# A change to a kernel

A Trainium2 kernel in Tile for eight cores. Each change is traced through the code before it is run; then its result is given, and at the end why.

## The inputs

From the reference program:

~~~python
D_MODEL = 1024
BATCH = 1
SEQ = 512
DEPTH = 2
DEC_BATCH = 1
DEC_SEQ = 512
PAST_LEN = 128
MLA_HEADS = 8
MLA_NOPE = 64
MLA_ROPE = 32
MLA_V = 64
Q_LORA = 256
KV_LORA = 128
ROPE_THETA = 10000.0
Q_BLOCK = 128
GDN_HEADS = 8
GDN_DK = 64
GDN_DV = 64
CONV_WIDTH = 3
CHUNK = 64
D_FF = -(-8 * D_MODEL // (3 * 256)) * 256
NORM_EPS = 1e-6
MIX_WIDTH = MLA_HEADS * MLA_V + GDN_HEADS * GDN_DV
QKV_CH = GDN_HEADS * (2 * GDN_DK + GDN_DV)
IN_SPLITS = (Q_LORA, KV_LORA, MLA_ROPE, QKV_CH, GDN_HEADS * GDN_DV, 2 * GDN_HEADS, 2 * GDN_HEADS)
IN_COLS = sum(IN_SPLITS)
IN_SPLIT_POINTS = tuple(int(v) for v in np.cumsum(IN_SPLITS)[:-1])
kernel_name = "hymba_mla_gdn_bidir_encoder"
_drawn_inputs = setup_float32
def setup_float32(seed: int = 0) -> dict:
    key = jax.random.key(0)
    ks = jax.random.split(key, 20)
    f32 = jnp.float32
    def w(k, shape, fan_in):
        return jax.random.normal(k, shape, f32) * (fan_in ** -0.5)
    def gain(k, shape):
        return 1.0 + 0.02 * jax.random.normal(k, shape, f32)
    dt = jnp.exp(jax.random.uniform(ks[12], (DEPTH, 2, GDN_HEADS), f32, math.log(1e-3), math.log(1e-1)))
    return {
        "x_prompt": jax.random.normal(ks[0], (BATCH, SEQ, D_MODEL), f32),
        "x_sample": jax.random.normal(ks[1], (DEC_BATCH, DEC_SEQ, D_MODEL), f32),
        "norm_attn": gain(ks[2], (DEPTH, D_MODEL)),
        "w_in": w(ks[3], (DEPTH, D_MODEL, IN_COLS), D_MODEL),
        "q_norm": gain(ks[4], (DEPTH, Q_LORA)),
        "w_q_up": w(ks[5], (DEPTH, Q_LORA, MLA_HEADS * (MLA_NOPE + MLA_ROPE)), Q_LORA),
        "kv_norm": gain(ks[6], (DEPTH, KV_LORA)),
        "w_kv_up": w(ks[7], (DEPTH, KV_LORA, MLA_HEADS * (MLA_NOPE + MLA_V)), KV_LORA),
        "conv_w": w(ks[8], (DEPTH, CONV_WIDTH, QKV_CH), CONV_WIDTH),
        "a_log": jnp.log(jax.random.uniform(ks[9], (DEPTH, 2, GDN_HEADS), f32, 1.0, 16.0)),
        "dt_bias": dt + jnp.log(-jnp.expm1(-dt)),
        "gdn_norm": gain(ks[10], (DEPTH, GDN_DV)),
        "w_out": w(ks[11], (DEPTH, MIX_WIDTH, D_MODEL), MIX_WIDTH),
        "norm_ffn": gain(ks[13], (DEPTH, D_MODEL)),
        "w_gate": w(ks[14], (DEPTH, D_MODEL, D_FF), D_MODEL),
        "w_up": w(ks[15], (DEPTH, D_MODEL, D_FF), D_MODEL),
        "w_down": w(ks[16], (DEPTH, D_FF, D_MODEL), D_FF),
        "norm_final": gain(ks[17], (D_MODEL,)),
    }
def setup_float32(seed=0):
    import zlib
    import numpy as np
    out = dict(_drawn_inputs(seed))
    spreads = {}
    factors = {'q_norm': 8.0, 'kv_norm': 8.0, 'gdn_norm': 3.859, 'norm_ffn': 2.701, 'norm_final': 2.867}
    for name, (base, spread) in spreads.items():
        noise = np.random.default_rng([zlib.crc32(name.encode()), seed]).standard_normal(out[name].shape)
        drawn = base * np.exp(spread * noise) if base else spread * noise
        out[name] = __import__('jax').numpy.asarray(drawn.astype(out[name].dtype))
    for name, factor in factors.items():
        out[name] = (out[name] * factor).astype(out[name].dtype)
    return out
def setup_inputs():
    return {k: jnp.asarray(v).astype(jnp.bfloat16) for k, v in setup_float32(0).items()}
~~~

## The kernel

This version passes the check below. Parts that the changes do not touch are left out, as marked.

~~~python
import numpy as np
import concourse.bass as bass
from concourse import mybir
bf = mybir.dt.bfloat16
hf = mybir.dt.float16
f32 = mybir.dt.float32
A = mybir.AluOpType
AF = mybir.ActivationFunctionType
AX = mybir.AxisListType
G8 = [list(range(8))]
EPS = 1e-6
FFN_COLS = 256
NFG = 2816 // FFN_COLS
NRING = 9
SET_EXP = "natural_log_exp_and_others"
SET_SILU = "silu_and_others"
def input_shard_spec():
    ax = ("core_a", "core_b", "hbm")
    return {"x_prompt": (None, ax, None), "x_sample": (None, ax, None)}
def _constants():
    c = {}
    p = np.arange(128)
    i64 = np.arange(64)
    t = p % 64
    blk = (p[:, None] // 64 == p[None, :] // 64)
    c["ident"] = np.eye(128)
    c["i2"] = (t[:, None] == i64[None, :]).astype(np.float64)
    c["ones2"] = blk.astype(np.float64)
    for d in range(2):
        valid = (i64[None, :] >= t[:, None]) if d == 0 else (i64[None, :] <= t[:, None])
        c[f"neg{d}"] = np.where(valid, 0.0, -60000.0)
        for lv in range(6):
            s = 1 << lv
            j, i = t[:, None], i64[None, :]
            same = (i // (2 * s)) == (j // (2 * s))
            if d == 0:
                m = same & ((i // s) % 2 == 1) & ((j // s) % 2 == 0)
# ... lines 38 to 49 stand in the diff
    inv = (np.float32(10000.0) ** (-np.arange(0, 32, 2, dtype=np.float32) / np.float32(32))).astype(np.float32)
# ... lines 51 to 76 stand in the diff
            return pp.tile([128, 512], f32, name="b", tag=tag)
        def mm(out, lhsT, rhs, start, stop):
            return PE.matmul(out, lhsT, rhs, start=start, stop=stop)
        NOSYNC = mybir.DependencyInfo(mybir.DependencyClass.NoSync, mybir.DependencyReason.DATA)
        tab = {"cur": None, "users": []}
        def ins_of(i):
            return getattr(i, "ins", i)
        def act(out, in_, fn, **kw):
            i = ins_of(S.activation(out, in_, fn, **kw))
            if fn in (AF.Exp, AF.Ln, AF.Silu):
                if tab["cur"] is not None:
                    tc.add_manual_dep(i, tab["cur"].name, NOSYNC, reason="act table")
                tab["users"].append(i)
            return i
        def table(name, after=()):
            i = ins_of(S.preload_act_table_set(name))
            for u in tab["users"] + list(after) + ([tab["cur"]] if tab["cur"] is not None else []):
                tc.add_manual_dep(i, u.name, NOSYNC, reason="act table")
            tab["cur"], tab["users"] = i, []
        x = cp.tile([128, 1024], f32, name="x")
# ... lines 97 to 109 stand in the diff
            return wp.tile([128, 4096], bf, name="wr", tag="wr", bufs=NRING)
        def load_pair(win, base):
            res = []
            for hg in range(2):
                t = ring()[:].rearrange("p (c a n) -> p c a n", c=8, a=2)
                for a in range(2):
                    o_ = base + a * 512 + hg * 256
# ... lines 117 to 126 stand in the diff
        V.memset(cc[:, 2:3], float(np.log(0.125)))
        V.memset(cc[:, 3:4], 0.0)
        bEPS, bONE, bQ, bZ = cc[:, 0:1], cc[:, 1:2], cc[:, 2:3], cc[:, 3:4]
        snd1 = cp.tile([128, 8, 264], hf, name="snd1")
        snd2 = cp.tile([128, 8, 576], hf, name="snd2")
        ysend = cp.tile([128, 8, 128], hf, name="ysend")
        P.memset(snd2[96:128, :, 0:512], 0.0)
        V.tensor_copy(x[:], xin[:])
        W = [dict() for _ in range(2)]
# ... lines 136 to 142 stand in the diff
            w["vz"] = load_pair(win, 1440)
            w["lat"] = ring()[:, 0:3328].rearrange("p (c n) -> p c n", c=8)
            nc.sync.dma_start(out=w["lat"], in_=win[:, :, 0:416])
            up = ring()
            w["qu"] = up[:, 0:1536].rearrange("p (c n) -> p c n", c=2)
# ... lines 148 to 183 stand in the diff
            act(junk[:], x[:], AF.Square, scale=1.0 / 32.0, accum_out=ss[:, 0:1])
            act(ss[:, 1:2], ss[:, 0:1], AF.Ln, bias=bEPS)
            act(ss[:, 2:3], ss[:, 1:2], AF.Exp, scale=-0.5)
# ... lines 187 to 198 left out
            return hT, xn, ss[:, 2:3]
        def chunked(ap3, r):
# ... lines 201 to 213 stand in the diff
            E32 = ap.tile([128, 32], f32, name="E32", tag="E32")
            act(E32[:], N32[:], AF.Exp)
            act(E32[:], E32[:], AF.Ln, bias=bONE)
            V.scalar_tensor_tensor(N32[:], X32[:], 0.0, E32[:], A.max, A.add)
# ... lines 218 to 224 stand in the diff
            V.tensor_copy(snd1[:, :, 256:260], gsend[:])
            V.tensor_tensor(snd1[:, :, 260:264], gsend[:], snd1[:, :, 256:260], A.subtract)
            for bi, nm in enumerate(("qk", "vz")):
                for hg in range(2):
                    pq = psum()
# ... lines 230 to 235 left out
                    dst = snd1[:, hg * 4:hg * 4 + 4, bi * 128:bi * 128 + 128]
                    src = pq[:].rearrange("p (h t) -> p h t", h=4)
                    if hg == 0:
                        S.copy(dst, src)
                    else:
                        V.tensor_copy(dst, src)
            rc1 = ap.tile([128, 8, 264], hf, name="rc1", tag="rc1")
            with tc.collective(replica_groups=G8, shared_outs=[rc1[:]], sems=1) as co:
                inc = co.remote_dma_broadcast_einops(rc1[:], snd1[:], remote_sem=co.sems[0], rearrange="R p S f -> S p R f")
                co.wait_inc(co.sems[0], inc, acquire=[rc1[:]])
            xnf = ap.tile([128, 1024], f32, name="xnf", tag="rp", bufs=2)
# ... lines 247 to 253 stand in the diff
            S.copy(hTl[:], ptl[:])
            plat = psum()
            for i, t_ in enumerate((hT, hTl)):
# ... lines 257 to 259 left out
            junk = ap.tile([128, 1024], hf, name="junk", tag="junk")
            act(junk[:, 0:256], plat[:, 0:256], AF.Square, scale=1.0 / 16.0, accum_out=s2[:, 0:1])
            act(junk[:, 256:384], plat[:, 256:384], AF.Square, scale=float(128.0 ** -0.5), accum_out=s2[:, 1:2])
            act(s2[:, 2:4], s2[:, 0:2], AF.Ln, bias=bEPS)
            act(s2[:, 4:6], s2[:, 2:4], AF.Exp, scale=-0.5)
            lnf = ap.tile([128, 384], f32, name="lnf", tag="lnf")
            ln = ap.tile([128, 2, 384], hf, name="ln", tag="ln")
            for i, (a, b) in enumerate(((0, 256), (256, 384))):
                V.scalar_tensor_tensor(lnf[:, a:b], plat[:, a:b], s2[:, 4 + i:5 + i], w["lg"][:, a:b], A.mult, A.mult)
            S.copy(ln[:, 0, :], lnf[:])
            V.tensor_tensor(ln[:, 1, :], lnf[:], ln[:, 0, :], A.subtract)
            plt_ = pp.tile([128, 8, 128], hf, name="plt", tag="b")
            for i in range(2):
                for c in range(3):
# ... lines 274 to 331 stand in the diff
                co.wait_inc(co.sems[0], inc, acquire=[yr[:]])
            wo = w["wo"]
            po = [psum(), psum()]
            for n in range(2):
                for h in range(8):
# ... lines 337 to 343 stand in the diff
            return t[:].rearrange("p r i -> p (r i)")
        def pr(t):
            return t[:].rearrange("p (r i) -> p r i", r=8)
        HS = (slice(0, 64), slice(64, 128))
        def small(out_t, lhs_fn, rhs_fn, start=True, stop=True, n=64):
# ... lines 349 to 355 stand in the diff
            ac = {}
            for nm, row, off, blk in (("k", 64, 0, 0), ("q", 0, 0, 0), ("v", 0, 128, 1), ("z", 64, 128, 1)):
                pc = psum()
                pcv = pr(pc)
                rs = slice(row, row + 64)
# ... lines 361 to 369 stand in the diff
                    mm(pcv[HS[s], 0:7, 63:64], cd[rs, blk, 2, :], rc1[rs, 1:8, o0:o0 + 1], False, True)
                a_ = t1("a" + nm)
# ... lines 372 to 377 stand in the diff
                V.tensor_tensor(sq[:], ac[nm][:], ac[nm][:], A.mult)
                pss = psum()
                mm(pss[:], ones2, fl(sq), True, True)
                lg = ap.tile([128, 512], f32, name="lgs", tag="lgs", bufs=3)
                act(lg[:], pss[:], AF.Ln, bias=bEPS)
                rs_ = t1("rs", 2)
                act(fl(rs_), lg[:], AF.Exp, scale=-0.5, bias=(bQ if nm == "q" else bZ))
                n_ = t1("n" + nm)
                V.tensor_tensor(n_[:], ac[nm][:], rs_[:], A.mult)
# ... lines 387 to 393 stand in the diff
            small(pkt, lambda s, r: kn[HS[s], r, :], lambda s, r: i2[HS[s], :])
            small(pvt, lambda s, r: ac["v"][HS[s], r, :], lambda s, r: i2[HS[s], :])
            small(pkk, lambda s, r: kn[HS[s], r, :], lambda s, r: kn[HS[s], r, :])
# ... lines 397 to 400 left out
            S.copy(fl(kk), pkk[:])
            V.tensor_copy(fl(qk), pqk[:])
            gh, gx = rc1[:, :, 256:260], rc1[:, :, 260:264]
# ... lines 404 to 411 stand in the diff
            nb_ = ap.tile([128, 16], f32, name="nb", tag="nb")
            V.scalar_tensor_tensor(nb_[:], ex[:, 3, :], -1.0, ex[:, 0, :], A.mult, A.mult)
# ... lines 414 to 432 left out
            for d in range(2):
# ... lines 434 to 441 left out
                LS = []
                for lv in range(6):
                    L_ = t1(f"LS{d}{lv}")
                    (P if lv >= 3 else V).tensor_tensor(
                        L_[:], M[:], B(f"m{1 - d}{lv}").unsqueeze(1).to_broadcast([128, 8, 64]), A.mult)
                    LS.append(L_)
                D[d].update(LS=LS)
            for d in range(2):
                pd, pe_ = psum(), psum()
                gsum(pe_, d, "incp", True)
                eg = t1(f"eg{d}")
                act(fl(eg), pe_[:], AF.Exp)
                mm(pr(pd), ident, rep8(B(f"neg{d}")), True, False)
                gsum(pd, d, "incp", False)
                radd(pd, d, 0, True)
                dec = t1(f"dec{d}")
                act(fl(dec), pd[:], AF.Exp)
                D[d].update(eg=eg, AT=dec)
            def xd(a, d, n=64):
                return ex[:, a, d * 8:d * 8 + 8].unsqueeze(2).to_broadcast([128, 8, n])
            for d in range(2):
# ... lines 463 to 465 left out
                XT = t1(f"XT{d}", 2)
                V.tensor_tensor(XT[:], i2r, pr(p1), A.subtract)
                X = t1(f"X{d}", 2)
                V.tensor_tensor(X[:], i2r, q["LS"][0][:], A.subtract)
                q["X"], q["XT"] = X, XT
            for lv in range(1, 6):
                for d in range(2):
                    q = D[d]
                    X, XT, L_ = q["X"], q["XT"], q["LS"][lv]
# ... lines 475 to 483 left out
                    if lv < 5:
                        px = psum()
                        small(px, lambda s, r: ZT[HS[s], r, :], lambda s, r: X[HS[s], r, :])
                        Xn = t1(f"X{d}", 2)
# ... lines 488 to 494 stand in the diff
                rhs = ap.tile([128, 8, 128], hf, name="rhs", tag=f"rhs{d}")
                P.tensor_tensor(rhs[:, :, 0:64], vtok[:], xd(3, d), A.mult)
                P.tensor_tensor(rhs[:, :, 64:128], ktok[:], nb_[:, d * 8:d * 8 + 8].unsqueeze(2).to_broadcast([128, 8, 64]), A.mult)
# ... lines 498 to 503 left out
                V.tensor_tensor(qg[:], qn[:], q["eg"][:], A.mult)
# ... lines 505 to 544 left out
            po = psum()
            for r in range(8):
                for s in range(2):
                    out = po[HS[s], r * 64:r * 64 + 64]
                    seq = []
                    for d in range(2):
                        q = D[d]
                        seq.append((q["U"][HS[s], r, :], q["AT"][HS[s], r, :]))
                        if r != (0 if d == 0 else 7):
                            seq.append((q["ST"][HS[s], r, :], q["QT"][HS[s], r, :]))
                    for n_, (a_, b_) in enumerate(seq):
                        mm(out, a_, b_, n_ == 0, n_ == len(seq) - 1)
            osq = t1("sq", 2)
            act(fl(osq), po[:], AF.Square)
            oz = t1("oz")
            V.tensor_tensor(oz[:], pr(po), zs[:], A.mult)
            pss = psum()
            mm(pss[:], ones2, fl(osq), True, True)
            lg = ap.tile([128, 512], f32, name="lgs", tag="lgs", bufs=3)
            act(lg[:], pss[:], AF.Ln, scale=1.0 / 64.0, bias=bEPS)
            rs_ = t1("rs", 2)
            act(fl(rs_), lg[:], AF.Exp, scale=-0.5)
            for s in range(2):
                V.tensor_tensor(ysend[64:128, :, s * 64:s * 64 + 64], oz[HS[s]], rs_[HS[s]], A.mult)
# ... lines 569 to 620 stand in the diff
            table(SET_SILU)
            ff = ap.tile([128, 22, 128], hf, name="ff", tag="rc2")
            for g in range(NFG):
                t = w["gu"][g]
                pg = psum()
                for i in range(2):
                    for f in range(2):
                        for c in range(8):
                            mm(pg[:, (i * 2 + f) * 128:(i * 2 + f) * 128 + 128], t[:, i, c, f * 128:f * 128 + 128], hT[:, c, :], c == 0, c == 7)
                sg = ap.tile([128, 256], hf, name="sg", tag="sg", bufs=3)
                act(sg[:], pg[:, 0:256], AF.Silu)
                V.tensor_tensor(ff[:, 2 * g:2 * g + 2, :].rearrange("p f t -> p (f t)"), pg[:, 256:512], sg[:], A.mult)
            po = [psum(), psum()]
            for k in range(22):
                for n in range(2):
                    mm(po[n][:], ff[:, k, :], w["wd"][k // 4][:, k % 4, n * 512:n * 512 + 512], k == 0, k == 21)
# ... lines 637 to 654 stand in the diff
        junk = ap.tile([128, 1024], hf, name="junk", tag="junk")
# ... lines 656 to 664 stand in the diff
                    for n in range(2)]
            for n in range(2):
                co.wait_inc(co.sems[n], incs[n], acquire=[gas[n]])
# ... lines 668 to 671 left out
~~~

## The check

Each version is built for the chip and then run in the instruction-level simulator with its race detector on. The run must end, and the outputs must be finite and agree with the reference within bounds. A version can fail by a data race, a semaphore race, a deadlock, NaN or inf, wrong values, a read of memory that it has not written, or a refusal by the build. The simulator fills memory that was never written with NaN and refuses most reads of bytes that still belong to an earlier tile. Tile gives a tile its slot at its first write; tiles of one tag take their slots in the order in which the code first writes them, while other ready work may be reordered; a deadlock over slots is found when the kernel is built.

## Change 1, to the kernel above

~~~diff
--- before.py
+++ after.py
@@ -38,12 +38,10 @@
             else:
                 m = same & ((i // s) % 2 == 0) & ((j // s) % 2 == 1)
             c[f"m{d}{lv}"] = m.astype(np.float64)
-    cf = {}
-    cf["onesf"] = blk.astype(np.float64)
     for d in range(2):
         a, b = t[:, None], t[None, :]
-        cf[f"str{d}"] = (blk & ((a > b) if d == 0 else (a < b))).astype(np.float64)
-        cf[f"inc{d}"] = (blk & ((a <= b) if d == 0 else (a >= b))).astype(np.float64)
+        c[f"str{d}"] = (blk & ((a > b) if d == 0 else (a < b))).astype(np.float64)
+        c[f"inc{d}"] = (blk & ((a <= b) if d == 0 else (a >= b))).astype(np.float64)
         c[f"incp{d}"] = ((t[:, None] <= i64[None, :]) if d == 0 else (t[:, None] >= i64[None, :])).astype(np.float64)
         c[f"incn{d}"] = -c[f"incp{d}"]
     pos = np.arange(512, dtype=np.float32)
@@ -51,26 +49,20 @@
     ang = pos[:, None] * inv[None, :]
     cos, sin = np.cos(ang), np.sin(ang)
     rope = np.concatenate([cos, cos, -sin, sin], 1).astype(np.float32).reshape(8, 64, 64)
-    return c, cf, rope
+    return c, rope
 def kernel(tc, ins, outs):
     nc = tc.nc
     PE, V, S, P = nc.tensor, nc.vector, nc.scalar, nc.gpsimd
-    cb, cf, rope = _constants()
-    offb, offf = {}, {}
+    cb, rope = _constants()
+    offb = {}
     o = 0
     for k, v in cb.items():
         offb[k] = (o, o + v.shape[1])
         o += v.shape[1]
     nb = o
-    o = 0
-    for k, v in cf.items():
-        offf[k] = (o, o + v.shape[1])
-        o += v.shape[1]
-    nf = o
     cb_d = nc.inline_tensor(np.concatenate(list(cb.values()), 1).astype(np.float16), name="cbf")
-    cf_d = nc.inline_tensor(np.concatenate(list(cf.values()), 1).astype(np.float32), name="cff")
     rope_d = nc.inline_tensor(rope, name="ropetab")
-    pid = nc.sync.partition_id()
+    pid = nc.gpsimd.partition_id()
     with tc.sbuf_pool(name="cst", bufs=1) as cp, tc.sbuf_pool(name="wts", bufs=1) as wp, \
             tc.sbuf_pool(name="act", bufs=1) as ap, tc.psum_pool(name="ps", bufs=4) as pp:
         def psum(tag="b"):
@@ -97,13 +89,16 @@
         xin = ap.tile([128, 1024], bf, name="xin", tag="xn")
         nc.sync.dma_start(out=xin[0:64, :], in_=ins["x_prompt"][0])
         nc.scalar.dma_start(out=xin[64:128, :], in_=ins["x_sample"][0])
+        gaf = cp.tile([128, 2, 2, 1024], bf, name="gaf")
+        nc.scalar.dma_start(out=gaf[:, 0, 0, :], in_=ins["norm_attn"][0].unsqueeze(0).to_broadcast([128, 1024]))
         CB = cp.tile([128, nb], hf, name="CB")
-        CF = cp.tile([128, nf], f32, name="CF")
         nc.scalar.dma_start(out=CB[:], in_=cb_d[:, :])
+        table(SET_EXP)
+        def sync_after(dma, to):
+            tc.add_manual_dep(ins_of(dma), ins_of(to).name,
+                              mybir.DependencyInfo(mybir.DependencyClass.Sync, mybir.DependencyReason.DATA), reason="gate")
         def B(k):
             return CB[:, offb[k][0]:offb[k][1]]
-        def F(k):
-            return CF[:, offf[k][0]:offf[k][1]]
         ident, i2, ones2 = B("ident"), B("i2"), B("ones2")
         i2r = i2.unsqueeze(1).to_broadcast([128, 8, 64])
         def ring():
@@ -117,10 +112,6 @@
                     nc.sync.dma_start(out=t[:, :, a, :], in_=win[:, :, o_:o_ + 256])
                 res.append(t)
             return res
-        def bcast_row(eng, src_ap, n, name, tag, bufs=1):
-            t = cp.tile([128, n], bf, name=name, tag=tag, bufs=bufs)
-            eng.dma_start(out=t[:], in_=src_ap.unsqueeze(0).to_broadcast([128, n]))
-            return t
         cc = cp.tile([128, 8], f32, name="cc")
         V.memset(cc[:, 0:1], EPS)
         V.memset(cc[:, 1:2], 1.0)
@@ -136,7 +127,7 @@
         def load_inproj(l):
             w = W[l]
             win = ins["w_in"][l].rearrange("(c p) n -> p c n", p=128)
-            w["ga"] = bcast_row(nc.scalar, ins["norm_attn"][l], 1024, "ga", "ga")
+            w["ga"], w["gf"] = gaf[:, 0, l, :], gaf[:, 1, l, :]
             w["ab"] = wp.tile([128, 8, 32], bf, name="wab", tag="wab")
             nc.sync.dma_start(out=w["ab"][:], in_=win[:, :, 2464:2496])
             w["qk"] = load_pair(win, 416)
@@ -148,36 +139,46 @@
             nc.sync.dma_start(out=w["qu"], in_=ins["w_q_up"][l].rearrange("(c p) n -> p c n", p=128))
             w["kv"] = up[:, 2048:3072]
             nc.sync.dma_start(out=w["kv"], in_=ins["w_kv_up"][l])
-        def load_small(l):
-            w = W[l]
-            e = nc.scalar
-            w["gf"] = bcast_row(e, ins["norm_ffn"][l], 1024, "gf", "gf")
-            w["dtb"] = bcast_row(e, ins["dt_bias"][l].rearrange("d h -> (d h)"), 16, "dtb", "dtb")
-            w["al"] = bcast_row(e, ins["a_log"][l].rearrange("d h -> (d h)"), 16, "al", "al")
-            w["lg"] = cp.tile([128, 384], bf, name="lg", tag="lg")
-            e.dma_start(out=w["lg"][:, 0:256], in_=ins["q_norm"][l].unsqueeze(0).to_broadcast([128, 256]))
-            e.dma_start(out=w["lg"][:, 256:384], in_=ins["kv_norm"][l].unsqueeze(0).to_broadcast([128, 128]))
-            w["gn"] = cp.tile([128, 1], bf, name="gn", tag="gn")
+        PX = nc.gpsimd
+        gnb = cp.tile([128, 2], bf, name="gnb")
+        cwb = cp.tile([128, 2, 2, 3], bf, name="cwb")
+        rt = cp.tile([128, 64], f32, name="rt")
+        smalls = cp.tile([128, 2, 2, 16], bf, name="smalls")
+        lgb = cp.tile([128, 2, 384], bf, name="lgb")
+        def load_smalls():
+            for i, nm in enumerate(("a_log", "dt_bias")):
+                PX.dma_start(out=smalls[:, i].rearrange("p l n -> p (l n)"),
+                             in_=ins[nm][:].rearrange("l d h -> (l d h)").unsqueeze(0).to_broadcast([128, 32]))
+            PX.dma_start(out=lgb[:, :, 0:256], in_=ins["q_norm"][:].unsqueeze(0).to_broadcast([128, 2, 256]))
+            PX.dma_start(out=lgb[:, :, 256:384], in_=ins["kv_norm"][:].unsqueeze(0).to_broadcast([128, 2, 128]))
             for s in range(2):
-                e.dma_start(out=w["gn"][s * 64:s * 64 + 64, :], in_=ins["gdn_norm"][l].rearrange("(p o) -> p o", o=1))
-            cw = cp.tile([128, 2, 3], bf, name="cw", tag="cw")
-            w["cwt"] = cw
-            for a in range(3):
-                dst = cw[(a % 2) * 64:(a % 2) * 64 + 64, a // 2, :]
-                nc.sync.dma_start(out=dst, in_=ins["conv_w"][l, :, bass.ds(pid * 64 + a * 512, 64)].rearrange("d p -> p d"))
-            w["gnf"] = cp.tile([128, 1], f32, name="gnf", tag="gnf")
-            V.tensor_copy(w["gnf"][:], w["gn"][:])
-            cwf = cp.tile([128, 2, 3], f32, name="cwf", tag="cwf")
-            V.tensor_copy(cwf[:, 0, :], cw[:, 0, :])
-            V.tensor_copy(cwf[0:64, 1, :], cw[0:64, 1, :])
-            cd = cp.tile([128, 2, 3, 64], bf, name="cd", tag="cd")
-            for d in range(3):
-                V.tensor_scalar(cd[:, 0, d, :], i2, cwf[:, 0, d:d + 1], None, A.mult)
-                V.tensor_scalar(cd[0:64, 1, d, :], i2[0:64, :], cwf[0:64, 1, d:d + 1], None, A.mult)
-            w["cd"] = cd
-            w["nea"] = cp.tile([128, 16], f32, name="nea", tag="nea")
-            act(w["nea"][:], w["al"][:], AF.Exp)
-            V.tensor_scalar(w["nea"][:], w["nea"][:], -1.0, None, A.mult)
+                PX.dma_start(out=gnb[s * 64:s * 64 + 64, :], in_=ins["gdn_norm"][:].rearrange("l p -> p l"))
+            for l in range(2):
+                for a in range(3):
+                    dst = cwb[(a % 2) * 64:(a % 2) * 64 + 64, l, a // 2, :]
+                    PX.dma_start(out=dst, in_=ins["conv_w"][l, :, bass.ds(pid * 64 + a * 512, 64)].rearrange("d p -> p d"))
+            for s in range(2):
+                PX.dma_start(out=rt[s * 64:s * 64 + 64, :], in_=rope_d[bass.ds(pid, 1), :, :].rearrange("o p t -> (o p) t"))
+            PX.dma_start(out=gaf[:, 0, 1, :], in_=ins["norm_attn"][1].unsqueeze(0).to_broadcast([128, 1024]))
+            PX.dma_start(out=gaf[:, 1, :, :], in_=ins["norm_ffn"][:].unsqueeze(0).to_broadcast([128, 2, 1024]))
+        def prep_smalls():
+            gnf = cp.tile([128, 2], f32, name="gnf")
+            P.tensor_copy(gnf[:], gnb[:])
+            cwf = cp.tile([128, 2, 2, 3], f32, name="cwf")
+            for l in range(2):
+                w = W[l]
+                P.tensor_copy(cwf[:, l, 0, :], cwb[:, l, 0, :])
+                P.tensor_copy(cwf[0:64, l, 1, :], cwb[0:64, l, 1, :])
+                cd = cp.tile([128, 2, 3, 64], bf, name=f"cd{l}")
+                for d in range(3):
+                    P.tensor_scalar(cd[:, 0, d, :], i2, cwf[:, l, 0, d:d + 1], None, A.mult)
+                    P.tensor_scalar(cd[0:64, 1, d, :], i2[0:64, :], cwf[0:64, l, 1, d:d + 1], None, A.mult)
+                w["cd"], w["gnf"], w["lg"], w["dtb"] = cd, gnf[:, l:l + 1], lgb[:, l, :], smalls[:, 1, l, :]
+            nea = cp.tile([128, 2, 16], f32, name="nea")
+            act(nea[:], smalls[:, 0], AF.Exp)
+            V.tensor_scalar(nea[:], nea[:], -1.0, None, A.mult)
+            for l in range(2):
+                W[l]["nea"] = nea[:, l, :]
         def rms_to_T(gain):
             ss = ap.tile([128, 4], f32, name="ss", tag="ss", bufs=2)
             junk = ap.tile([128, 1024], hf, name="junk", tag="junk")
@@ -201,13 +202,14 @@
             return ap3[:, r, :]
         def layer(l):
             w = W[l]
-            table(SET_EXP)
+            if l:
+                table(SET_EXP)
             hT, xn, rsx = rms_to_T(w["ga"])
             pab = psum()
             for c in range(8):
                 mm(pab[:, 0:32], hT[:, c, :], w["ab"][:, c, :], c == 0, c == 7)
             X32 = ap.tile([128, 32], f32, name="X32", tag="X32")
-            V.tensor_tensor(X32[:, 0:16], pab[:, 0:16], w["dtb"][:], A.add)
+            V.tensor_tensor(X32[:, 0:16], pab[:, 0:16], w["dtb"], A.add)
             V.tensor_scalar(X32[:, 16:32], pab[:, 16:32], -1.0, None, A.mult)
             N32 = ap.tile([128, 32], f32, name="N32", tag="N32")
             V.scalar_tensor_tensor(N32[:], X32[:], -1.0, X32[:], A.mult, A.min)
@@ -218,7 +220,7 @@
             gsend = ap.tile([128, 8, 4], f32, name="gsend", tag="gsend")
             V.tensor_tensor(gsend[:, :, 0:2].rearrange("p h d -> p d h"),
                             N32[:, 0:16].rearrange("p (d h) -> p d h", d=2),
-                            w["nea"][:].rearrange("p (d h) -> p d h", d=2), A.mult)
+                            w["nea"].rearrange("p (d h) -> p d h", d=2), A.mult)
             V.tensor_scalar(gsend[:, :, 0:2], gsend[:, :, 0:2], -500.0, None, A.max)
             V.tensor_scalar(gsend[:, :, 2:4].rearrange("p h d -> p d h"),
                             N32[:, 16:32].rearrange("p (d h) -> p d h", d=2), -1.0, None, A.mult)
@@ -247,7 +249,7 @@
             xlo = ap.tile([128, 1024], hf, name="xlo", tag="junk")
             hTl = ap.tile([128, 8, 128], hf, name="hTl", tag="hTl")
             ptl = pp.tile([128, 8, 128], hf, name="ptl", tag="b")
-            V.scalar_tensor_tensor(xnf[:], x[:], rsx, w["ga"][:], A.mult, A.mult)
+            V.scalar_tensor_tensor(xnf[:], x[:], rsx, w["ga"], A.mult, A.mult)
             V.tensor_tensor(xlo[:], xnf[:], xn[:], A.subtract)
             for c in range(8):
                 PE.transpose(ptl[:, c, :], xlo[:, c * 128:c * 128 + 128], ident)
@@ -274,58 +276,67 @@
                     PE.transpose(plt_[:, i * 3 + c, :], ln[:, i, c * 128:c * 128 + 128], ident)
             latT = ap.tile([128, 6, 128], hf, name="latT", tag="latT")
             S.copy(latT[:], plt_[:, 0:6, :])
-            cosb, snb, spb = rt[:, 0:32], rt[:, 32:48], rt[:, 48:64]
-            def rope(src, n):
-                t = ap.tile([128, 2, 4, 32], f32, name="rpt", tag="rpt", bufs=2)
-                def bc(v, m):
-                    return v.unsqueeze(1).to_broadcast([128, n, m])
-                V.tensor_tensor(t[:, 0, 0:n, :], src, bc(cosb, 32), A.mult)
-                V.tensor_tensor(t[:, 1, 0:n, 0:16], src[:, :, 16:32], bc(snb, 16), A.mult)
-                V.tensor_tensor(t[:, 1, 0:n, 16:32], src[:, :, 0:16], bc(spb, 16), A.mult)
-                V.tensor_tensor(t[:, 0, 0:n, :], t[:, 0, 0:n, :], t[:, 1, 0:n, :], A.add)
-                return t[:, 0, 0:n, :]
-            def qk_tile(tag, **kw):
-                return ap.tile([128, 8, 96], hf, name="qkt", tag=tag, **kw)
-            qh, ql, kh, kl = qk_tile("rhs0"), qk_tile("rhs1"), qk_tile("lgs", bufs=3), qk_tile("lgs", bufs=3)
-            for hg in range(2):
-                pq = psum()
-                hs = slice(hg * 4, hg * 4 + 4)
+            ac, last = gdn_conv(l, rc1)
+            W[l]["wo"] = load_wo(l, w["conv0"])
+            W[l]["gu"] = [load_gu(l, 0, w["conv0"])]
+            with tc.issue_after(last):
+                cosb, snb, spb = rt[:, 0:32], rt[:, 32:48], rt[:, 48:64]
+                def rope(src, n):
+                    t = ap.tile([128, 2, 4, 32], f32, name="rpt", tag="rpt", bufs=2)
+                    def bc(v, m):
+                        return v.unsqueeze(1).to_broadcast([128, n, m])
+                    V.tensor_tensor(t[:, 0, 0:n, :], src, bc(cosb, 32), A.mult)
+                    V.tensor_tensor(t[:, 1, 0:n, 0:16], src[:, :, 16:32], bc(snb, 16), A.mult)
+                    V.tensor_tensor(t[:, 1, 0:n, 16:32], src[:, :, 0:16], bc(spb, 16), A.mult)
+                    V.tensor_tensor(t[:, 0, 0:n, :], t[:, 0, 0:n, :], t[:, 1, 0:n, :], A.add)
+                    return t[:, 0, 0:n, :]
+                def qk_tile(tag, **kw):
+                    return ap.tile([128, 8, 96], hf, name="qkt", tag=tag, **kw)
+                qh, ql, kh, kl = qk_tile("rhs0"), qk_tile("rhs1"), qk_tile("lgs", bufs=3), qk_tile("lgs", bufs=3)
+                for hg in range(2):
+                    pq = psum()
+                    hs = slice(hg * 4, hg * 4 + 4)
+                    for i in range(2):
+                        for c in range(2):
+                            mm(pq[:, 0:384], latT[:, i * 3 + c, :], w["qu"][:, c, hg * 384:hg * 384 + 384], i + c == 0, i + c == 2)
+                    pqv = pq[:, 0:384].rearrange("p (h e) -> p h e", h=4)
+                    S.copy(qh[:, hs, 0:64], pqv[:, :, 0:64])
+                    V.tensor_tensor(ql[:, hs, 0:64], pqv[:, :, 0:64], qh[:, hs, 0:64], A.subtract)
+                    rr = rope(pqv[:, :, 64:96], 4)
+                    V.tensor_copy(qh[:, hs, 64:96], rr)
+                    V.tensor_tensor(ql[:, hs, 64:96], rr, qh[:, hs, 64:96], A.subtract)
+                pk = psum()
+                kvw = w["kv"].rearrange("p (h e) -> p h e", h=8)
                 for i in range(2):
-                    for c in range(2):
-                        mm(pq[:, 0:384], latT[:, i * 3 + c, :], w["qu"][:, c, hg * 384:hg * 384 + 384], i + c == 0, i + c == 2)
-                pqv = pq[:, 0:384].rearrange("p (h e) -> p h e", h=4)
-                S.copy(qh[:, hs, 0:64], pqv[:, :, 0:64])
-                V.tensor_tensor(ql[:, hs, 0:64], pqv[:, :, 0:64], qh[:, hs, 0:64], A.subtract)
-                rr = rope(pqv[:, :, 64:96], 4)
-                V.tensor_copy(qh[:, hs, 64:96], rr)
-                V.tensor_tensor(ql[:, hs, 64:96], rr, qh[:, hs, 64:96], A.subtract)
-            pk = psum()
-            kvw = w["kv"].rearrange("p (h e) -> p h e", h=8)
-            for i in range(2):
-                mm(pk[:], latT[:, 3 * i + 2, :], kvw[:, :, 0:64], i == 0, i == 1)
-            pkv = pk[:].rearrange("p (h e) -> p h e", h=8)
-            S.copy(kh[:, :, 0:64], pkv)
-            V.tensor_tensor(kl[:, :, 0:64], pkv, kh[:, :, 0:64], A.subtract)
-            kr = rope(plat[:, 384:416].unsqueeze(1), 1)
-            V.tensor_copy(kh[:, :, 64:96], kr.to_broadcast([128, 8, 32]))
-            V.tensor_tensor(kl[:, :, 64:96], kr.to_broadcast([128, 8, 32]), kh[:, :, 64:96], A.subtract)
-            pv_ = psum()
-            mm(pv_[:], latT[:, 2, :], kvw[:, :, 64:128], True, True)
-            S.copy(snd2[:, :, 512:576], pv_[:].rearrange("p (h e) -> p h e", h=8))
-            for i, t_ in enumerate((qh, ql, kh, kl)):
-                pt4 = pp.tile([128, 8, 128], hf, name="pt4", tag="b")
-                for h in range(8):
-                    PE.transpose(pt4[0:96, h, :], t_[:, h, :], ident)
-                if i % 2 == 0:
-                    S.copy(snd2[0:96, :, i * 128:i * 128 + 128], pt4[0:96])
-                else:
-                    V.tensor_copy(snd2[0:96, :, i * 128:i * 128 + 128], pt4[0:96])
+                    mm(pk[:], latT[:, 3 * i + 2, :], kvw[:, :, 0:64], i == 0, i == 1)
+                pkv = pk[:].rearrange("p (h e) -> p h e", h=8)
+                S.copy(kh[:, :, 0:64], pkv)
+                V.tensor_tensor(kl[:, :, 0:64], pkv, kh[:, :, 0:64], A.subtract)
+                kr = rope(plat[:, 384:416].unsqueeze(1), 1)
+                V.tensor_copy(kh[:, :, 64:96], kr.to_broadcast([128, 8, 32]))
+                V.tensor_tensor(kl[:, :, 64:96], kr.to_broadcast([128, 8, 32]), kh[:, :, 64:96], A.subtract)
+                pv_ = psum()
+                mm(pv_[:], latT[:, 2, :], kvw[:, :, 64:128], True, True)
+                S.copy(snd2[:, :, 512:576], pv_[:].rearrange("p (h e) -> p h e", h=8))
+                for i, t_ in enumerate((qh, ql, kh, kl)):
+                    pt4 = pp.tile([128, 8, 128], hf, name="pt4", tag="b")
+                    for h in range(8):
+                        PE.transpose(pt4[0:96, h, :], t_[:, h, :], ident)
+                    if i % 2 == 0:
+                        S.copy(snd2[0:96, :, i * 128:i * 128 + 128], pt4[0:96])
+                    else:
+                        V.tensor_copy(snd2[0:96, :, i * 128:i * 128 + 128], pt4[0:96])
             rc2 = ap.tile([128, 8, 576], hf, name="rc2", tag="rc2")
             with tc.collective(replica_groups=G8, shared_outs=[rc2[:]], sems=1) as co:
                 inc = co.remote_dma_broadcast_einops(rc2[:], snd2[:], remote_sem=co.sems[0], rearrange="R p S f -> S p R f")
                 co.wait_inc(co.sems[0], inc, acquire=[rc2[:]])
-            gdn(l, rc1)
+            gdn(l, rc1, ac)
             mla(l, rc2)
+            W[l]["gu"] += [load_gu(l, g, w["sc0"]) for g in range(1, NFG)]
+            W[l]["wd"] = [load_wd(l, k) for k in range(6)]
+            if l == 0:
+                load_inproj(1)
+            DUMP(tc,f'ys{l}',ysend[:])
             yr = ap.tile([128, 8, 128], hf, name="yr", tag="rc1")
             with tc.collective(replica_groups=G8, shared_outs=[yr[:]], sems=1) as co:
                 inc = co.remote_dma_broadcast_einops(yr[:], ysend[:], remote_sem=co.sems[0], rearrange="R p S f -> S p R f")
@@ -337,7 +348,9 @@
                     mm(po[n][:], yr[:, h, :], wo[n][:, h, :], h == 0, h == 7)
             for n in range(2):
                 V.tensor_tensor(x[:, n * 512:n * 512 + 512], po[n][:], x[:, n * 512:n * 512 + 512], A.add)
+            DUMP(tc,f'xm{l}',x[:])
             ffn(l)
+            DUMP(tc,f'xf{l}',x[:])
         def t1(name, bufs=1, dt=hf):
             return ap.tile([128, 8, 64], dt, name=name, tag=name, bufs=bufs)
         def fl(t):
@@ -349,7 +362,7 @@
             for r in range(8):
                 for s in range(2):
                     mm(out_t[HS[s], r * n:(r + 1) * n], lhs_fn(s, r), rhs_fn(s, r), start, stop)
-        def gdn(l, rc1):
+        def gdn_conv(l, rc1):
             w = W[l]
             cd = w["cd"]
             table(SET_SILU)
@@ -361,9 +374,10 @@
                 for s in range(2):
                     o0 = off + s * 64
                     if nm == "z":
-                        mm(pcv[HS[s]], i2[rs, :], rc1[rs, :, o0:o0 + 64], True, True)
+                        last = mm(pcv[HS[s]], i2[rs, :], rc1[rs, :, o0:o0 + 64], True, True)
                         continue
-                    mm(pcv[HS[s]], cd[rs, blk, 1, :], rc1[rs, :, o0:o0 + 64], True, False)
+                    i0 = mm(pcv[HS[s]], cd[rs, blk, 1, :], rc1[rs, :, o0:o0 + 64], True, False)
+                    w.setdefault("conv0", i0)
                     mm(pcv[HS[s], :, 1:64], cd[rs, blk, 0, :], rc1[rs, :, o0:o0 + 63], False, False)
                     mm(pcv[HS[s], 1:8, 0:1], cd[rs, blk, 0, :], rc1[rs, 0:7, o0 + 63:o0 + 64], False, False)
                     mm(pcv[HS[s], :, 0:63], cd[rs, blk, 2, :], rc1[rs, :, o0 + 1:o0 + 64], False, False)
@@ -372,6 +386,9 @@
                 act(fl(a_), pc[:], AF.Silu)
                 ac[nm] = a_
             table(SET_EXP)
+            return ac, ins_of(last)
+        def gdn(l, rc1, ac):
+            w = W[l]
             nrm = {}
             for nm in ("k", "q"):
                 sq = t1("sq", 2)
@@ -387,7 +404,7 @@
                 nrm[nm] = n_
             kn, qn = nrm["k"], nrm["q"]
             zs = t1("zs")
-            V.tensor_scalar(zs[:], ac["z"][:], w["gnf"][:], None, A.mult)
+            V.tensor_scalar(zs[:], ac["z"][:], w["gnf"], None, A.mult)
             gl = ap.tile([128, 8, 4], f32, name="gl", tag="gl")
             V.tensor_tensor(gl[:], rc1[:, :, 256:260], rc1[:, :, 260:264], A.add)
             pkt, pvt, pkk, pqk = psum(), psum(), psum(), psum()
@@ -404,8 +421,9 @@
             g_ = gl[:, :, 0:2]
             pg = psum()
             for d in range(2):
-                for a, k in enumerate((f"inc{d}", f"str{d}", "onesf")):
-                    mm(pg[:, a * 16 + d * 8:a * 16 + d * 8 + 8], F(k), gl[:, :, d], True, True)
+                for a, k in enumerate((f"inc{d}", f"str{d}", "ones2")):
+                    for i in range(2):
+                        mm(pg[:, a * 16 + d * 8:a * 16 + d * 8 + 8], B(k), rc1[:, :, 256 + 4 * i + d], i == 0, i == 1)
             ex = ap.tile([128, 4, 16], f32, name="ex", tag="ex")
             act(ex[:, 0:3, :].rearrange("p a r -> p (a r)"), pg[:, 0:48], AF.Exp)
             act(ex[:, 3, :].rearrange("p (d r) -> p r d", d=2), gl[:, :, 2:4], AF.Exp)
@@ -488,7 +506,7 @@
                         if d == 0:
                             S.copy(fl(Xn), px[:])
                         else:
-                            V.tensor_copy(fl(Xn), px[:])
+                            P.tensor_copy(fl(Xn), px[:])
                         q["X"] = Xn
             for d in range(2):
                 q = D[d]
@@ -569,52 +587,67 @@
         def mla(l, rc2):
             isc = float(96.0 ** -0.5)
             mx = ap.tile([128, 8, 3], f32, name="mx", tag="mx")
-            for hv in range(2):
-                po = psum("m")
-                for r in range(4 * hv, 4 * hv + 4):
-                    p = psum("m")
-                    for i, (a, b) in enumerate(((0, 0), (0, 1), (1, 0))):
-                        for s in range(2):
-                            qo, ko = a * 128 + s * 64, 256 + b * 128 + s * 64
-                            mm(pr(p)[HS[s]], rc2[0:96, r, qo:qo + 64], rc2[0:96, :, ko:ko + 64], i == 0, i == 2)
-                    V.reduce_max(mx[:, r, 0:1], p[:], axis=AX.X)
-                    V.tensor_scalar(mx[:, r, 1:2], mx[:, r, 0:1], -isc, None, A.mult)
-                    pe_ = ap.tile([128, 512], hf, name="pexp", tag="pexp", bufs=3)
-                    act(pe_[:], p[:], AF.Exp, scale=isc, bias=mx[:, r, 1:2], accum_out=mx[:, r, 2:3])
-                    rd = ap.tile([128, 1], f32, name="rd", tag="rd", bufs=3)
-                    V.reciprocal(rd[:], mx[:, r, 2:3])
-                    dg = ap.tile([128, 64], hf, name="dg", tag="dg", bufs=3)
-                    V.tensor_scalar(dg[:], i2, rd[:], None, A.mult)
-                    pT = psum("m")
-                    small(pT, lambda s, k: pe_[HS[s], k * 64:k * 64 + 64], lambda s, k: dg[HS[s], :])
-                    PTs = t1("PTs", 2)
-                    if r % 2 == 0:
-                        S.copy(fl(PTs), pT[:])
-                    else:
-                        V.tensor_copy(fl(PTs), pT[:])
-                    for k in range(8):
-                        for s in range(2):
-                            mm(po[HS[s], (r - 4 * hv) * 64:(r - 4 * hv) * 64 + 64], rc2[HS[s], k, 512:576], PTs[HS[s], k, :], k == 0, k == 7)
-                for s in range(2):
-                    S.copy(ysend[0:64, 4 * hv:4 * hv + 4, s * 64:s * 64 + 64], po[HS[s], 0:256].rearrange("p (r t) -> p r t", r=4))
-        def load_gu(l, g):
+            pos = {}
+            def scores(r):
+                p = psum("m")
+                for i, (a, b) in enumerate(((0, 0), (0, 1), (1, 0))):
+                    for s in range(2):
+                        qo, ko = a * 128 + s * 64, 256 + b * 128 + s * 64
+                        i0 = mm(pr(p)[HS[s]], rc2[:, r, qo:qo + 64], rc2[:, :, ko:ko + 64], i == 0, i == 2)
+                        W[l].setdefault("sc0", i0)
+                V.reduce_max(mx[:, r, 0:1], p[:], axis=AX.X)
+                V.tensor_scalar(mx[:, r, 1:2], mx[:, r, 0:1], -isc, None, A.mult)
+                pe_ = ap.tile([128, 512], hf, name="pexp", tag="pexp", bufs=3)
+                act(pe_[:], p[:], AF.Exp, scale=isc, bias=mx[:, r, 1:2], accum_out=mx[:, r, 2:3])
+                rd = ap.tile([128, 1], f32, name="rd", tag="rd", bufs=3)
+                V.reciprocal(rd[:], mx[:, r, 2:3])
+                dg = ap.tile([128, 64], hf, name="dg", tag="dg", bufs=3)
+                V.tensor_scalar(dg[:], i2, rd[:], None, A.mult)
+                return pe_, dg
+            def pvs(r, pe_, dg):
+                hv = r // 4
+                if r % 4 == 0:
+                    pos[hv] = psum("m")
+                po = pos[hv]
+                pT = psum("m")
+                small(pT, lambda s, k: pe_[HS[s], k * 64:k * 64 + 64], lambda s, k: dg[HS[s], :])
+                PTs = t1("PTs", 2)
+                if r % 2 == 0:
+                    S.copy(fl(PTs), pT[:])
+                else:
+                    V.tensor_copy(fl(PTs), pT[:])
+                for k in range(8):
+                    for s in range(2):
+                        mm(po[HS[s], (r - 4 * hv) * 64:(r - 4 * hv) * 64 + 64], rc2[HS[s], k, 512:576], PTs[HS[s], k, :], k == 0, k == 7)
+                if r % 4 == 3:
+                    for s in range(2):
+                        S.copy(ysend[0:64, 4 * hv:4 * hv + 4, s * 64:s * 64 + 64], po[HS[s], 0:256].rearrange("p (r t) -> p r t", r=4))
+            nxt = scores(0)
+            for r in range(8):
+                cur_, nxt = nxt, scores(r + 1) if r < 7 else None
+                pvs(r, *cur_)
+        def load_gu(l, g, gate=None):
             t = ring()[:].rearrange("p (i c n) -> p i c n", i=2, c=8)
             for i, nm in enumerate(("w_gate", "w_up")):
-                nc.sync.dma_start(out=t[:, i], in_=ins[nm][l].rearrange("(c p) n -> p c n", p=128)[:, :, g * FFN_COLS:(g + 1) * FFN_COLS])
+                dm = nc.sync.dma_start(out=t[:, i], in_=ins[nm][l].rearrange("(c p) n -> p c n", p=128)[:, :, g * FFN_COLS:(g + 1) * FFN_COLS])
+                if gate is not None:
+                    sync_after(dm, gate)
             return t
         def load_wd(l, k):
             n_ = min(4, 22 - 4 * k)
             t = ring()[:, 0:n_ * 1024].rearrange("p (c n) -> p c n", c=n_)
             nc.sync.dma_start(out=t, in_=ins["w_down"][l, k * 512:k * 512 + n_ * 128, :].rearrange("(c p) n -> p c n", p=128))
             return t
-        def load_wo(l):
-            W[l]["wo"] = []
+        def load_wo(l, gate):
+            res = []
             for n in range(2):
                 t = ring()[:].rearrange("p (h n) -> p h n", h=8)
                 for a in range(2):
-                    nc.sync.dma_start(out=t[a * 64:a * 64 + 64, :, :],
-                                      in_=ins["w_out"][l, a * 512:a * 512 + 512, n * 512:n * 512 + 512].rearrange("(h p) n -> p h n", p=64))
-                W[l]["wo"].append(t)
+                    dm = nc.sync.dma_start(out=t[a * 64:a * 64 + 64, :, :],
+                                           in_=ins["w_out"][l, a * 512:a * 512 + 512, n * 512:n * 512 + 512].rearrange("(h p) n -> p h n", p=64))
+                    sync_after(dm, gate)
+                res.append(t)
+            return res
         def ffn(l):
             w = W[l]
             hT, _, _ = rms_to_T(w["gf"])
@@ -637,18 +670,9 @@
             for n in range(2):
                 V.tensor_tensor(x[:, n * 512:n * 512 + 512], po[n][:], x[:, n * 512:n * 512 + 512], A.add)
         load_inproj(0)
-        load_small(0)
-        rt = cp.tile([128, 64], f32, name="rt")
-        for s in range(2):
-            nc.sync.dma_start(out=rt[s * 64:s * 64 + 64, :], in_=rope_d[bass.ds(pid, 1), :, :].rearrange("o p t -> (o p) t"))
-        nc.scalar.dma_start(out=CF[:], in_=cf_d[:, :])
+        load_smalls()
+        prep_smalls()
         for l in range(2):
-            if l == 1:
-                load_inproj(1)
-                load_small(1)
-            load_wo(l)
-            W[l]["gu"] = [load_gu(l, g) for g in range(NFG)]
-            W[l]["wd"] = [load_wd(l, k) for k in range(6)]
             layer(l)
         table(SET_EXP)
         ss = ap.tile([128, 4], f32, name="ss", tag="ss", bufs=2)
@@ -656,9 +680,10 @@
         act(junk[:], x[:], AF.Square, scale=1.0 / 32.0, accum_out=ss[:, 0:1])
         act(ss[:, 1:2], ss[:, 0:1], AF.Ln, bias=bEPS)
         act(ss[:, 2:3], ss[:, 1:2], AF.Exp, scale=-0.5)
-        gfin = bcast_row(nc.scalar, ins["norm_final"][:], 1024, "gfin", "ga")
+        gfin = gaf[:, 0, 0, :]
+        nc.scalar.dma_start(out=gfin, in_=ins["norm_final"][:].unsqueeze(0).to_broadcast([128, 1024]))
         xo = ap.tile([128, 1024], bf, name="xn", tag="xn")
-        V.scalar_tensor_tensor(xo[:], x[:], ss[:, 2:3], gfin[:], A.mult, A.mult)
+        V.scalar_tensor_tensor(xo[:], x[:], ss[:, 2:3], gfin, A.mult, A.mult)
         gas = [ring()[:].rearrange("p (r n) -> p r n", r=8) for _ in range(2)]
         with tc.collective(replica_groups=G8, shared_outs=gas, sems=2) as co:
             incs = [co.remote_dma_broadcast_einops(gas[n], xo[:, n * 512:n * 512 + 512], remote_sem=co.sems[n], repeat="R p f -> S p R f")
~~~

### Trace

1. The hunks, in order.
- `_constants`: `cf` is gone. `str{d}` and `inc{d}` join `c` as fp16, and `ones2` replaces `onesf`.
- Kernel head: `CF`, `cf_d` and `offf` are removed, and `pid` comes from gpsimd.
- Setup: adds `gaf` [128,2,2,1024] bf16, an early `table(SET_EXP)` and `sync_after`; `F` and `bcast_row` go.
- `load_small` is split into `load_smalls` (gpsimd DMAs) and `prep_smalls` (Pool copies and scales, one Exp).
- `layer`: `table` runs only for l=1, and gains become slices. `gdn_conv` is called before the q/k build, which sits under `tc.issue_after(last)`. Weight loads move inside, and three `DUMP` calls appear.
- `gdn`: split in two. Gate sums use `B(k)` on `rc1` in two passes, and one evacuation becomes `P.tensor_copy(fl(Xn), px[:])`.
- `mla`: pipelined into `scores` and `pvs`, with scores reading all 128 partitions of `rc2`.
- `load_wo` now returns a list, and `load_wo` and `load_gu` take gates. The tail puts `gfin` in `gaf[:, 0, 0, :]`.

2. Constants. Do `str`, `inc` and `ones2` survive fp16? They hold only 0 and 1, so they are exact. `offb` is built over `cb`, so `B("inc0")` resolves. `ones2` and the former `onesf` were both made from `blk`. All `B(k)` here are [128,128], giving M=128. No `F(` remains in the printed lines.

3. Gate sums. The old operand was `gl[:, :, d]` = `rc1[.., 256+d] + rc1[.., 260+d]`. The new one is `rc1[:, :, 256 + 4 * i + d]`: for d=0, columns 256 then 260; for d=1, 257 then 261. `snd1` stores the high part at 256:260 and the remainder at 260:264, so the two passes sum to the same value. Each eight-column group runs start then stop before the next group starts. The Trainium skill's PSUM page says `first_mm` clears bits over the bank but not data, so finished groups keep their values.

4. Small vectors. Who writes `smalls[:, 1, l, :]`? The i=1 DMA writes `dt_bias`, 32 values as (l d h), so slice l holds 16 values. `smalls[:, 0]` is `a_log`, and `nea[:, l, :]` is its negated Exp. `gnb` gets both layers on both halves. `cwb` covers a=0 (rows 0-63, blk 0), a=1 (rows 64-127, blk 0) and a=2 (rows 0-63, blk 1). The upper half of blk 1 is unwritten, and `prep_smalls` reads only `cwb[0:64, l, 1, :]`. In the convolution v uses row=0, blk=1, so `cd[0:64, 1, ..]` is written; z uses `i2` and never reads `cd`. `rt` is declared and filled before `layer`. The Pool operands in `prep_smalls` are all SBUF, which that engine may use.

5. Norm gains. `gaf[:, 0, 0, :]` is loaded on the scalar queue, `[0,1]` and `[1,:]` on gpsimd. The last reader of `[0,0]` is layer 0's `xnf` computation. `gfin` overwrites it after layer 1 through the same tile, so the tracked write-after-read closes it.

6. PSUM around the moved convolution. `plat` stays live until `kr = rope(plat[:, 384:416].unsqueeze(1), 1)`, now behind `last`. Tag `b` has 4 slots. Can the four `pc` tiles k, q, v, z proceed with `plat` held? Three slots remain, and each `pc` is released by a Silu or, in the printed pattern, its activation, none of which needs `plat`. The fourth takes the first's freed slot. A strict rotation would wait on `plat`, but slots come from a free pool.

7. Ring of 9, layer 0. `load_inproj` writes 2+2+1+1 = 6; `wo` makes 8 and `gu[0]` makes 9. Then ten `gu`, six `wd` and six for layer 1 follow. `gu[1]` to `gu[6]` take the six in-projection slots, whose readers precede or accompany the `snd2` build. `gu[7]` and `gu[8]` take the `wo` slots after the output projection, and `gu[9]` takes `gu[0]`'s after the first FFN group. The gates are `conv0` and `sc0`, neither of which reads a later ring tile. No cycle appears. `sync_after` is handed `i0` through `ins_of`, and the `setdefault` calls run before `w["conv0"]` and `w["sc0"]` are used.

8. `mla` tiles. Tag `m` order is p0, p1, pT0, po, p2, pT1, and so on. With four slots, p2 takes p0's slot once its max and Exp are done. At r=4, p5 and then a new `po` follow; the old `po` is released by the copies closing r=3. `pexp`, `dg` and `rd` have 3 buffers with at most two live. Scores on `rc2[:, r, qo:qo + 64]` now read rows 96-127, columns 0-511. These come from `snd2`, where `P.memset(snd2[96:128, :, 0:512], 0.0)` wrote zero, so the extra products vanish.

9. Inverse iteration. The new line is `P.tensor_copy(fl(Xn), px[:])`. Where does `px` live? `px = psum()` returns `pp.tile([128, 512], f32, ...)` from `tc.psum_pool`, so it is a PSUM bank. `P` is `nc.gpsimd`. The Trainium skill's PSUM page states that GpSimd can neither read nor write PSUM, and that an operation of that engine with a PSUM operand fails the back end's verifier ("GPSIMD Instructions cannot access PSUM"). Is the line reached? `for lv in range(1, 6)`, `for d in range(2)`, `if lv < 5`, else branch for d=1: lv=1, 2, 3, 4 in each layer, eight instructions. The engine is named explicitly, so nothing reroutes it. This is illegal on every build.

10. `DUMP(tc,f'ys{l}',ysend[:])`: who defines the name? Module lines 1 to 37 and the head of `kernel` are printed, the diff adds no definition, and the omitted ranges lie inside helper functions or at the file's end. No printed line defines it. If it is absent, Python stops with a NameError while building, later in the trace than step 9's instruction. This too ends before any simulation.

11. Weighing. The gate sums, small vectors, ring order, `mla` slots and zero-padded scores all close. The Pool read of PSUM is certain and independent of schedule. The undefined `DUMP` would stop the build as well. Runtime classes would need a built kernel, so the forecast is a refusal, first caused by the GpSimd copy from `px`.

Verdict before the run: the build refuses it (chance of passing: 2 in 100).

### Result

The version was refused by the build.

~~~text
   ValueError: I-1232 (InstTensorCopy): ins[0], tensor 'b_1214', is in PSUM, which the Pool engine (nc.gpsimd) cannot read or write, and the compiler refuses it. Issue this instruction on nc.vector or nc.scalar, or give it a tensor in SBUF
~~~

## Why change 1 failed

Another version passed the same check. Against the failing version (the hunks that bear on the fault; 14 others are left out):

~~~diff
--- before.py
+++ after.py
@@ -506,7 +505,7 @@
                         if d == 0:
                             S.copy(fl(Xn), px[:])
                         else:
-                            P.tensor_copy(fl(Xn), px[:])
+                            V.tensor_copy(fl(Xn), px[:])
                         q["X"] = Xn
             for d in range(2):
                 q = D[d]
~~~

The refused line is `P.tensor_copy(fl(Xn), px[:])` in the inverse iteration, with `P` bound to `nc.gpsimd`. Its source comes from `px = psum()`, which returns `pp.tile([128, 512], f32, name="b", tag=tag)` from `tc.psum_pool(name="ps", bufs=4)`. The input is therefore a PSUM tile.

The message says this of I-1232, an `InstTensorCopy`: `ins[0]`, tensor `'b_1214'`, is in PSUM, which the Pool engine cannot read or write. The name `b` matches the tile name in `psum()`. Other PSUM tiles share that name, but this is the only Pool copy with a PSUM operand that the change adds, and the version before it was built, so the refused instruction is this copy from `px`.

The line runs for d == 1 and lv 1 to 4, which is four copies per layer and eight over two layers. The operand is illegal on every schedule. The deciding rule stands in both the message and the Trainium skill's PSUM page: GpSimd has no PSUM access, and the back end's verifier rejects such an operand.

The repair restores `V.tensor_copy(fl(Xn), px[:])`, the form in the version before the change. VectorE may read PSUM, so this cures the fault. The 14 other hunks of the passing version are left out as not bearing on the fault.

On a chip. The build refuses this version, so no program exists and nothing reaches a chip.

The trace in hindsight. The forecast was right. Step 9 decided it, tracing `px` to the PSUM pool and `P` to `nc.gpsimd`. Its count of eight instructions recomputes as one direction, four levels and two layers. 

Step 10's second fault, the undefined `DUMP`, is not settled. The message does not mention it, and it does not show whether the refusal came as the copy was traced, before the first `DUMP`, or later.

Steps 3 to 8 closed risks that a refused build never tested. Step 6's free-pool argument rested on the builder's slot choice. The printed part of the passing version does not show whether it keeps the nine-slot ring, so step 7's order stays untested here.

To carry over. When a copy or elementwise operation is moved to another engine, trace each operand to its pool. On `nc.gpsimd`, any tile from a PSUM pool makes the instruction illegal.
